# Finer-grained opening of the first layer: per-chunk modulation, smaller x loads, and split products for the first projection block

A Trainium2 kernel in Tile, reviewed for correctness before it was run.

## The reference

~~~python
import jax, jax.numpy as jnp
from jax import lax
import numpy as np
D_MODEL = 2048
BATCH = 1
SEQ = 256
DEPTH = 2
N_MIXERS = 2
N_FOX = (DEPTH + 1) // 2
N_SWA = DEPTH // 2
Q_BLOCK = 128
FOX_HEADS = 16
FOX_HEAD_DIM = D_MODEL // FOX_HEADS
FOX_WIDTH = FOX_HEADS * FOX_HEAD_DIM
SWA_HEAD_DIM = 64
SWA_Q_HEADS = D_MODEL // SWA_HEAD_DIM
SWA_KV_HEADS = SWA_Q_HEADS // 8
SWA_GROUP = SWA_Q_HEADS // SWA_KV_HEADS
SWA_WINDOW = 128
ROPE_THETA = 500000.0
ROPE_DIM = SWA_HEAD_DIM // 4
D_FF = 5632
CONV_WIDTH = 3
DEEPNORM_ALPHA = (2.0 * DEPTH) ** 0.25
DEEPNORM_BETA = (8.0 * DEPTH) ** -0.25
LN_EPS = 1e-5
ADA_SCALE = 0.2
MAX_POS_OFFSET = 4096
kernel_name = "hybrid_fox_swa_sink_convffn_deepnorm_adaln"
def layer_norm(x, g, b):
    xf = x.astype(jnp.float32)
    mu = jnp.mean(xf, axis=-1, keepdims=True)
    var = jnp.mean(jnp.square(xf - mu), axis=-1, keepdims=True)
    y = (xf - mu) * lax.rsqrt(var + LN_EPS)
    return (y * g.astype(jnp.float32) + b.astype(jnp.float32)).astype(x.dtype)
def rope_partial(t, pos):
    inv_freq = ROPE_THETA ** (-jnp.arange(0, ROPE_DIM, 2, dtype=jnp.float32) / ROPE_DIM)
    ang = pos.astype(jnp.float32)[..., None] * inv_freq
    cos = jnp.cos(ang)[:, :, None, :]
    sin = jnp.sin(ang)[:, :, None, :]
    tr = t[..., :ROPE_DIM].astype(jnp.float32)
    t1, t2 = tr[..., :ROPE_DIM // 2], tr[..., ROPE_DIM // 2:]
    rot = jnp.concatenate([t1 * cos - t2 * sin, t2 * cos + t1 * sin], axis=-1)
    return jnp.concatenate([rot.astype(t.dtype), t[..., ROPE_DIM:]], axis=-1)
def fox_attention(h, w_in, b_f, w_o):
    B, S, _ = h.shape
    H, dh = FOX_HEADS, FOX_HEAD_DIM
    proj = h @ w_in
    q = proj[..., :FOX_WIDTH].reshape(B, S, H, dh)
    k = proj[..., FOX_WIDTH:2 * FOX_WIDTH].reshape(B, S, H, dh)
    v = proj[..., 2 * FOX_WIDTH:3 * FOX_WIDTH].reshape(B, S, H, dh)
    f_logit = proj[..., 3 * FOX_WIDTH:] + b_f
    log_f = jax.nn.log_sigmoid(f_logit.astype(jnp.float32))
    cum = jnp.cumsum(log_f, axis=1).transpose(0, 2, 1)
    nb = S // Q_BLOCK
    q_blocks = q.reshape(B, nb, Q_BLOCK, H, dh).transpose(1, 0, 2, 3, 4)
    cq_blocks = cum.reshape(B, H, nb, Q_BLOCK).transpose(2, 0, 1, 3)
    key_pos = jnp.arange(S)
    scale = FOX_HEAD_DIM ** -0.5
    def one_block(args):
        qb, cqb, bi = args
        s = jnp.einsum('bqhd,bkhd->bhqk', qb, k).astype(jnp.float32) * scale
        s = s + cqb[..., None] - cum[:, :, None, :]
        q_pos = bi * Q_BLOCK + jnp.arange(Q_BLOCK)
        causal = key_pos[None, :] <= q_pos[:, None]
        s = jnp.where(causal, s, -jnp.inf)
        p = jax.nn.softmax(s, axis=-1).astype(v.dtype)
        return jnp.einsum('bhqk,bkhd->bqhd', p, v)
    o = lax.map(one_block, (q_blocks, cq_blocks, jnp.arange(nb)))
    o = o.transpose(1, 0, 2, 3, 4).reshape(B, S, FOX_WIDTH)
    return o @ w_o
def swa_attention(h, pos, w_in, sinks, w_o):
    B, S, _ = h.shape
    Hq, Hk, G, dh = SWA_Q_HEADS, SWA_KV_HEADS, SWA_GROUP, SWA_HEAD_DIM
    proj = h @ w_in
    q = proj[..., :Hq * dh].reshape(B, S, Hq, dh)
    k = proj[..., Hq * dh:(Hq + Hk) * dh].reshape(B, S, Hk, dh)
    v = proj[..., (Hq + Hk) * dh:].reshape(B, S, Hk, dh)
    q = rope_partial(q, pos)
    k = rope_partial(k, pos)
    nb = S // Q_BLOCK
    qb = q.reshape(B, nb, Q_BLOCK, Hk, G, dh)
    def band(t):
        tb = t.reshape(B, nb, Q_BLOCK, Hk, dh)
        prev = jnp.concatenate([jnp.zeros_like(tb[:, :1]), tb[:, :-1]], axis=1)
        return jnp.concatenate([prev, tb], axis=2)
    kb, vb = band(k), band(v)
    s = jnp.einsum('bnqhgd,bnkhd->bnhgqk', qb, kb).astype(jnp.float32) * (dh ** -0.5)
    qi = jnp.arange(Q_BLOCK)[:, None]
    kj = jnp.arange(2 * Q_BLOCK)[None, :]
    rel = qi + Q_BLOCK - kj
    key_abs = (jnp.arange(nb) * Q_BLOCK)[:, None] - Q_BLOCK + kj
    mask = (rel >= 0)[None] & (rel < SWA_WINDOW)[None] & (key_abs[:, None, :] >= 0)
    s = jnp.where(mask[None, :, None, None], s, -jnp.inf)
    sink = jnp.broadcast_to(sinks.astype(jnp.float32).reshape(1, 1, Hk, G, 1, 1), s.shape[:-1] + (1,))
    p = jax.nn.softmax(jnp.concatenate([s, sink], axis=-1), axis=-1)[..., :-1].astype(v.dtype)
    o = jnp.einsum('bnhgqk,bnkhd->bnqhgd', p, vb).reshape(B, S, Hq * dh)
    return o @ w_o
def conv_ffn(h, w_up, conv_w, conv_b, w_down):
    S = h.shape[1]
    u = h @ w_up
    up = jnp.pad(u, ((0, 0), (CONV_WIDTH - 1, 0), (0, 0)))
    u = sum(up[:, j:j + S] * conv_w[j] for j in range(CONV_WIDTH)) + conv_b
    g, val = u[..., :D_FF], u[..., D_FF:]
    return (jax.nn.silu(g) * val) @ w_down
def setup_inputs(seed: int = 0) -> dict:
    key = jax.random.key(seed)
    ks = jax.random.split(key, 20)
    f32 = jnp.float32
    n = lambda k, shape, s: (jax.random.normal(k, shape, f32) * s)
    D = D_MODEL
    x = n(ks[0], (BATCH, SEQ, D), 1.0)
    c = n(ks[1], (BATCH, D), 1.0)
    offset = jax.random.randint(ks[2], (BATCH, 1), 0, MAX_POS_OFFSET, dtype=jnp.int32)
    positions = (offset + jnp.arange(SEQ, dtype=jnp.int32)[None, :]).astype(jnp.int32)
    fox_w_in = n(ks[3], (N_FOX, D, 3 * FOX_WIDTH + FOX_HEADS), D ** -0.5)
    fox_b_f = n(ks[4], (N_FOX, FOX_HEADS), 0.1)
    fox_w_o = n(ks[5], (N_FOX, FOX_WIDTH, D), FOX_WIDTH ** -0.5 * DEEPNORM_BETA)
    swa_w_in = n(ks[6], (N_SWA, D, (SWA_Q_HEADS + 2 * SWA_KV_HEADS) * SWA_HEAD_DIM), D ** -0.5)
    swa_sinks = n(ks[7], (N_SWA, SWA_Q_HEADS), 0.5)
    swa_w_o = n(ks[8], (N_SWA, SWA_Q_HEADS * SWA_HEAD_DIM, D), (SWA_Q_HEADS * SWA_HEAD_DIM) ** -0.5 * DEEPNORM_BETA)
    ada_w = n(ks[9], (DEPTH, D, 6 * D), ADA_SCALE * D ** -0.5)
    ada_b = n(ks[10], (DEPTH, 6 * D), 0.02)
    ffn_w_up = n(ks[11], (DEPTH, D, 2 * D_FF), D ** -0.5)
    ffn_conv_w = n(ks[12], (DEPTH, CONV_WIDTH, 2 * D_FF), CONV_WIDTH ** -0.5)
    ffn_conv_b = n(ks[13], (DEPTH, 2 * D_FF), 0.02)
    ffn_w_down = n(ks[14], (DEPTH, D_FF, D), D_FF ** -0.5 * DEEPNORM_BETA)
    ln_mix_g = 1.0 + n(ks[15], (DEPTH, D), 0.02)
    ln_mix_b = n(ks[16], (DEPTH, D), 0.02)
    ln_ffn_g = 1.0 + n(ks[17], (DEPTH, D), 0.02)
    ln_ffn_b = n(ks[18], (DEPTH, D), 0.02)
    return {"x": x, "c": c, "positions": positions,
            "fox_w_in": fox_w_in, "fox_b_f": fox_b_f, "fox_w_o": fox_w_o,
            "swa_w_in": swa_w_in, "swa_sinks": swa_sinks, "swa_w_o": swa_w_o,
            "ada_w": ada_w, "ada_b": ada_b,
            "ffn_w_up": ffn_w_up, "ffn_conv_w": ffn_conv_w, "ffn_conv_b": ffn_conv_b, "ffn_w_down": ffn_w_down,
            "ln_mix_g": ln_mix_g, "ln_mix_b": ln_mix_b, "ln_ffn_g": ln_ffn_g, "ln_ffn_b": ln_ffn_b}
def reference(x, c, positions, fox_w_in, fox_b_f, fox_w_o, swa_w_in, swa_sinks, swa_w_o,
              ada_w, ada_b, ffn_w_up, ffn_conv_w, ffn_conv_b, ffn_w_down,
              ln_mix_g, ln_mix_b, ln_ffn_g, ln_ffn_b):
    c_act = jax.nn.silu(c)
    for i in range(DEPTH):
        mod = c_act @ ada_w[i] + ada_b[i]
        sh1, sc1, g1, sh2, sc2, g2 = jnp.split(mod[:, None, :], 6, axis=-1)
        h = x * (1.0 + sc1) + sh1
        j = i // N_MIXERS
        if i % N_MIXERS == 0:
            y = fox_attention(h, fox_w_in[j], fox_b_f[j], fox_w_o[j])
        else:
            y = swa_attention(h, positions, swa_w_in[j], swa_sinks[j], swa_w_o[j])
        x = layer_norm(DEEPNORM_ALPHA * x + (1.0 + g1) * y, ln_mix_g[i], ln_mix_b[i])
        h = x * (1.0 + sc2) + sh2
        y = conv_ffn(h, ffn_w_up[i], ffn_conv_w[i], ffn_conv_b[i], ffn_w_down[i])
        x = layer_norm(DEEPNORM_ALPHA * x + (1.0 + g2) * y, ln_ffn_g[i], ln_ffn_b[i])
    return x
_drawn_inputs = setup_inputs
def setup_inputs(seed=0):
    import zlib
    import numpy as np
    out = dict(_drawn_inputs(seed))
    spreads = {}
    factors = {'fox_b_f': 6.275, 'swa_sinks': 8.0, 'ada_b': 2.834, 'ffn_conv_b': 6.378}
    for name, (base, spread) in spreads.items():
        noise = np.random.default_rng([zlib.crc32(name.encode()), seed]).standard_normal(out[name].shape)
        drawn = base * np.exp(spread * noise) if base else spread * noise
        out[name] = __import__('jax').numpy.asarray(drawn.astype(out[name].dtype))
    for name, factor in factors.items():
        out[name] = (out[name] * factor).astype(out[name].dtype)
    return out
~~~

## The kernel before

This version passed the check below.

Parts that the change does not touch are left out, as marked.

~~~python
import math
from contextlib import ExitStack
import numpy as np
import concourse.bass as bass
import concourse.tile as tile
from concourse import mybir
from concourse._compat import with_exitstack
F32 = mybir.dt.float32
F32R = mybir.dt.float32r
I32 = mybir.dt.int32
AF = mybir.ActivationFunctionType
ALU = mybir.AluOpType
AX = mybir.AxisListType
P = 128
D = 2048
S = 256
NT = S // P
KC = D // P
DEPTH = 2
FH = 16
FW = 2048
SQ = 32
SKV = 4
SG = SQ // SKV
DH2 = 64
DFF = 5632
CW = 3
ALPHA = (2.0 * DEPTH) ** 0.25
EPS = 1e-5
ROPE_DIM = 16
ROPE_THETA = 500000.0
NEG = -1.0e30
WB = 512
UK = 4
@with_exitstack
def hybrid_trunk(ctx: ExitStack, tc: tile.TileContext, a: dict, out: bass.AP):
# ... lines 37 to 40 left out
    cst = ctx.enter_context(tc.tile_pool(name="cst", bufs=1))
    wp = ctx.enter_context(tc.tile_pool(name="wp", bufs=6))
    hl = ctx.enter_context(tc.tile_pool(name="hl", bufs=4))
    gp = ctx.enter_context(tc.tile_pool(name="gp", bufs=28))
    tp = ctx.enter_context(tc.tile_pool(name="tp", bufs=4))
    sp = ctx.enter_context(tc.tile_pool(name="sp", bufs=4))
    psp = ctx.enter_context(tc.tile_pool(name="psp", bufs=8, space=bass.MemoryType.PSUM))
    def wtile(name="w"):
        return wp.tile([P, UK, WB], F32, tag="w", name=name)
    def gtile(name="g"):
        return gp.tile([P, 2, S], F32R, tag="g", name=name)
    def ttile(name="t"):
        return tp.tile([P, 2 * S], F32, tag="t", name=name)
    def bank(name="sm"):
        return psp.tile([P, 512], F32, tag="ps", name=name)
    def w_banks():
        return [bank("ws").rearrange("p (a s) -> p a s", a=2) for _ in range(2)]
    def x_banks():
        return [bank("xs") for _ in range(NT)]
    def mm(o, lhsT, rhs, start=False, stop=False, **kw):
        return nc.tensor.matmul(o, lhsT, rhs, start=start, stop=stop, **kw)
    def pin(ins, on=True):
        if on:
            tc.keep_in_program_order(ins)
    def split(h, l, src):
        nc.scalar.copy(h, src)
        nc.vector.tensor_tensor(l, src, f32(h), op=ALU.subtract)
    def split_v(h, l, src):
        nc.vector.tensor_copy(h, src)
        nc.vector.tensor_tensor(l, src, f32(h), op=ALU.subtract)
    NADA = 6 * KC
    NF = 2 * DFF // P
    HR = ROPE_DIM // 2
    cb = cst.tile([P, D], F32, name="cb")
    nc.sync.dma_start(cb, a["c"][0].partition_broadcast(P))
    acol = cst.tile([P, DEPTH, NADA], F32, name="acol")
    nc.gpsimd.dma_start(acol, a["ada_b"])
    ones = ttile("ones")[:, :P]
    nc.gpsimd.memset(ones, 1.0)
    ident = cst.tile([P, P], F32, name="ident")
    nc.gpsimd.memset(ident, 0.0)
    nc.gpsimd.affine_select(out=ident, in_=ident, compare_op=ALU.not_equal, fill=1.0, base=0,
                            pattern=[[-1, P]], channel_multiplier=1)
    mask = cst.tile([P, 3, P], F32, name="mask")
# ... lines 85 to 89 left out
    sel = cst.tile([P, 2, FH], F32, name="sel")
# ... lines 91 to 95 left out
    x = cst.tile([P, NT, D], F32, name="x")
    nc.scalar.activation(cb, cb, AF.Silu)
    for v in (1, 4):
        c1 = acol[:, :, v * KC:(v + 2) * KC]
        nc.gpsimd.tensor_scalar_add(c1, c1, 1.0)
    onesr = cst.tile([P, P], F32R, name="onesr")
    nc.vector.tensor_copy(onesr, ones)
    lcol = cst.tile([P, 4, DEPTH, KC], F32, name="lcol")
    ccol = cst.tile([P, DEPTH, CW + 1, NF], F32, name="ccol")
    sink = cst.tile([P, SQ], F32, name="sink")
    nsink = cst.tile([P, SQ], F32, name="nsink")
    sint = cst.tile([P, NT, HR], F32, name="sint")
    cost = cst.tile([P, NT, HR], F32, name="cost")
    def columns():
        nc.gpsimd.dma_start(lcol, a["ln_col"])
        nc.gpsimd.dma_start(ccol, a["conv_col"])
        yield
    def rotary():
        nc.gpsimd.dma_start(sink, a["swa_sinks"][0].partition_broadcast(P))
        posr = cst.tile([P, NT], I32, name="posr")
        nc.gpsimd.dma_start(posr, a["positions"])
        for _ in range(3):
            yield
        nc.vector.tensor_scalar_mul(nsink, sink, -1.0)
        posc = cst.tile([P, NT], F32, name="posc")
        nc.vector.tensor_copy(posc, posr)
        inv = [float(np.float32(ROPE_THETA ** (-2.0 * i / ROPE_DIM))) for i in range(HR)]
        ang = cst.tile([P, NT, HR], F32, name="ang")
        for i in range(HR):
            nc.vector.tensor_scalar_mul(ang[:, :, i], posc, inv[i])
        nturn = cst.tile([P, NT, HR], F32, name="nturn")
        nint = cst.tile([P, NT, HR], I32, name="nint")
        nc.vector.tensor_scalar_mul(nturn, ang, 1.0 / (2.0 * math.pi))
        nc.vector.tensor_copy(nint, nturn)
        nc.vector.tensor_copy(nturn, nint)
        c1 = 6.28125
        c2 = float(np.float32(np.floor((2 * math.pi - c1) * 2 ** 21) / 2 ** 21))
        c3 = 2 * math.pi - c1 - c2
        for cc in (c1, c2, c3):
            nc.vector.scalar_tensor_tensor(ang, nturn, -cc, ang, op0=ALU.mult, op1=ALU.add)
        PI = float(np.nextafter(np.float32(math.pi), np.float32(0)))
        nc.vector.tensor_scalar(ang, ang, PI, -PI, op0=ALU.min, op1=ALU.max)
        nc.vector.scalar_tensor_tensor(nturn, ang, -1.0, ang, op0=ALU.mult, op1=ALU.max)
        nc.vector.tensor_scalar(nturn, nturn, -1.0, 0.5 * math.pi, op0=ALU.mult, op1=ALU.add)
        yield
        nc.scalar.activation(sint, ang, AF.Sin)
        nc.scalar.activation(cost, nturn, AF.Sin)
    feeds, post, work = [], [], []
    def then(fn, alone=False):
        if alone:
            lone.add(fn)
        work.append(fn)
        if len(work) == 1 and not ahead[0]:
            settle()
    ahead = [0]
    def settle(left=0):
        while work and (ahead[0] > left or not left):
            f = work.pop(0)
            rest(f, *work)
            f()
# ... lines 156 to 168 left out
    def defer(gen):
        post.append(gen)
    def run_post():
        for g in list(post):
# ... lines 173 to 178 left out
    def stream(wsrc, row0, col, ks, use, spare={}):
        ks, pend = list(ks), {}
        for kc in ks[::2]:
# ... lines 182 to 185 left out
            elif g % UK == 0 and kc + 2 in ks:
                W = wtile()
                pin(nc.sync.dma_start(W, src), False)
                w, pend[kc + 2] = W[:, :2], W[:, 2:]
            else:
                if halves:
                    w = halves.pop()
                else:
                    W = wtile()
                    w = W[:, :2]
                    halves.append(W[:, 2:])
                pin(nc.sync.dma_start(w, src[:, g % UK:g % UK + 2]), False)
            h, l = spare.get(kc) or (hl.tile([P, 2, WB], F32R, tag=n, name=n) for n in ("wh", "wl"))
            pin(nc.scalar.copy(h, w), False)
            def go(kc=kc, h=h, l=l):
                ahead[0] -= 1
                run_post()
                use(kc, h, l)
                if feeds:
                    feeds.pop(0)()
                tick()
            def residual_(w=w, h=h, l=l, go=go):
                pin(nc.vector.tensor_tensor(l, w, f32(h), op=ALU.subtract), behind[0] > 0)
                behind[0] -= 1
                del residuals[go]
            ahead[0] += 1
            weights.add(go)
            residuals[go] = residual_
            work.append(go)
            settle(2)
    def x_mm(ps, kc, h, l, stat, last, first=0, ts=range(NT)):
        for t in ts:
            for i in range(2):
                xh, xl = stat(kc + i, t)
                mm(ps[t], xh, h[:, i, :], start=kc + i == first)
                mm(ps[t], xh, l[:, i, :])
                mm(ps[t], xl, h[:, i, :], stop=kc + i == last)
    def x_mm_end(ps, stat, nk, n):
        kept = []
        def use(kc, h, l):
            end = kc >= nk - 2 * n
            x_mm(ps, kc, h, l, stat, nk - 1, ts=(0,) if end else range(NT))
            if end:
                kept.append((kc, h, l))
            if kc + 2 >= nk:
                for e in kept:
                    x_mm(ps, *e, stat, nk - 1, ts=(1,))
        return use
    def w_mm(ps, kc, h, l, last=KC - 1, first=0):
        for i in range(2):
            for f in range(4):
                o = ps[f // 2][:, f % 2, :]
                wh, wl = h[:, i, f * P:(f + 1) * P], l[:, i, f * P:(f + 1) * P]
                mm(o, wh, hH[:, kc + i, :], start=kc + i == first and f % 2 == 0, skip_group_check=True)
                mm(o, wh, hL[:, kc + i, :], skip_group_check=True)
                mm(o, wl, hH[:, kc + i, :], stop=kc + i == last, skip_group_check=True)
    def spares(nk):
        t = [hpad[:, 56 + i * 2 * WB:56 + (i + 1) * 2 * WB].rearrange("p (a f) -> p a f", a=2) for i in range(8)]
        return {nk - 16 + 2 * i: (t[2 * i], t[2 * i + 1]) for i in range(4)}
    def x_stationary(wsrc, col, k0, nk, stat, end=0):
        ps = x_banks()
        use = x_mm_end(ps, stat, nk, end) if end else lambda kc, h, l: x_mm(ps, kc, h, l, stat, nk - 1)
        stream(wsrc, k0, col, list(range(nk)), use, spares(nk) if end == 8 else {})
        return ps
    def w_stationary(wsrc, col):
        ps = w_banks()
        stream(wsrc, 0, col, list(range(KC)), lambda kc, h, l: w_mm(ps, kc, h, l))
        return ps
    bg = {"wait": [], "run": [], "n": 0, "at": 0, "gap": 1}
    def later(gens, lag=1):
        bg["wait"].extend((g, lag) for g in gens)
    def step():
        bg["n"] += 1
        for e in list(bg["run"]):
            e[1] += 1
            if e[1] % e[2] == 0 and next(e[0], bg) is bg:
                bg["run"].remove(e)
        if bg["wait"] and bg["n"] >= bg["at"]:
            g, lag = bg["wait"].pop(0)
            bg["at"] = bg["n"] + bg["gap"]
            if next(g, bg) is not bg:
                bg["run"].append([g, 0, lag])
    def drain():
        while bg["wait"] or bg["run"]:
            step()
    def tick():
        ada_tick()
        if not feeds:
            step()
    cols = {}
    gates = {}
    ada_list = [(0, 3), (0, 2), (0, 4), (0, 5), (1, 0), (1, 1), (1, 3), (1, 2), (1, 4), (1, 5)]
    ada = {"gen": None, "debt": 0.0, "rate": 0.0, "gate_free": True}
    def ada_column(l, v, k, cv):
        w = wtile("wa").rearrange("p a f -> p (a f)")
        pin(nc.sync.dma_start(w, a["ada_w"][l, v * KC + k]), False)
        return nc.vector.tensor_tensor_reduce(w, w, cb, 1.0, acol[:, l, v * KC + k:v * KC + k + 1],
                                              ALU.mult, ALU.add, cv[:, k:k + 1])
    def ada_vector(l, v):
        cv = cst.tile([P, KC], F32, tag=f"cv{v}", name="cv")
        for k in range(KC):
            pin(ada_column(l, v, k, cv), True)
            yield
        if v % 3 < 2:
            cols[l, v] = cv
            ada["held"] = v == 4
            return
        gh, gl = (sp.tile([P, KC], F32R, tag=n, bufs=1, name=n) for n in ("gh", "gl"))
        split_v(gh, gl, cv)
        while not ada["gate_free"]:
            yield
        ada["gate_free"] = False
        g = cst.tile([P, D], F32, tag="gate", name="gate")
        nd = D // WB
        diag, ps = {}, {}
        for j in range(nd + 2):
            if j > 1:
                nc.scalar.copy(g[:, (j - 2) * WB:(j - 1) * WB], ps.pop(j - 2))
            if 0 < j <= nd:
                ps[j - 1] = bank()
                for i, d in enumerate(diag.pop(j - 1)):
                    mm(ps[j - 1], onesr, d, start=i == 0, stop=i == 1)
            if j < nd:
                diag[j] = [gtile(n).rearrange("p a b -> p (a b)") for n in ("dh", "dl")]
                for d, c in zip(diag[j], (gh, gl)):
                    for q in range(WB // P):
                        k = j * (WB // P) + q
                        nc.scalar.mul(d[:, q * P:(q + 1) * P], ident, f32(c)[:, k:k + 1])
            ada["debt"] += 0.5
            yield
        gates[l, v] = g
    def ada_step():
        if ada["gen"] is None:
            if not ada_list or ada.get("held"):
                return
            ada["gen"] = ada_vector(*ada_list.pop(0))
        if next(ada["gen"], ada) is ada:
            ada["gen"] = None
    def ada_tick():
        ada["debt"] += ada["rate"]
        while ada["debt"] >= 1.0:
            ada["debt"] -= 1.0
            ada_step()
    def ada_need(l, v):
        while (l, v) not in cols and (l, v) not in gates:
            ada_step()
    hpad = cst.tile([P, 2 * KC * S + 64], F32R, name="hH")
    hH = hL = None
    def place(o):
        nonlocal hH, hL
        hH, hL = (hpad[:, o + a * KC * S:o + (a + 1) * KC * S].rearrange("p (k s) -> p k s", s=S) for a in range(2))
    place(20)
    def mod_turn(k, n=1):
        ps = [bank() for _ in range(n)]
        os = []
        for j in range(2):
            o = ps[j % n][:, j // n * S:(j // n + 1) * S]
            for t in range(NT):
                nc.tensor.transpose(o[:, t * P:(t + 1) * P], x[:, t, (k + j) * P:(k + j + 1) * P], ident)
            os.append(o)
        return os
    def mod_pair(G, B, k, ps, fast=False, keep=False, on_act=False):
        tmp = ttile()
        if fast:
            for j in range(2):
                o = tmp[:, j * S:(j + 1) * S]
                g, b = G[:, k + j:k + j + 1], B[:, k + j:k + j + 1]
                pin(nc.scalar.activation(hH[:, k + j, :], ps[j], AF.Identity, bias=b, scale=g), keep)
                nc.vector.tensor_scalar(o, ps[j], g, b, op0=ALU.mult, op1=ALU.add)
                nc.vector.tensor_tensor(hL[:, k + j, :], o, f32(hH[:, k + j, :]), op=ALU.subtract)
            return
        pin(nc.scalar.activation(tmp[:, :S], ps[0], AF.Identity, bias=B[:, k:k + 1], scale=G[:, k:k + 1]), keep)
        if on_act:
            pin(nc.scalar.activation(tmp[:, S:], ps[1], AF.Identity, bias=B[:, k + 1:k + 2], scale=G[:, k + 1:k + 2]), keep)
        else:
            nc.vector.tensor_scalar(tmp[:, S:], ps[1], G[:, k + 1:k + 2], B[:, k + 1:k + 2],
                                    op0=ALU.mult, op1=ALU.add)
        split(hH[:, k:k + 2, :], hL[:, k:k + 2, :], tmp.rearrange("p (j s) -> p j s", j=2))
    def hstat(kc, t):
        return hH[:, kc, t * P:(t + 1) * P], hL[:, kc, t * P:(t + 1) * P]
    def spin(o, n):
        for _ in range(n):
            pin(mm(o[:, :3 * P], ident, mask.rearrange("p a b -> p (a b)"), start=True, stop=True))
    def modulate(G, B, norm, o=None):
        def feed(k):
            if k % 4 == 0:
                norm(k // 4)
            mod_pair(G, B, k, mod_turn(k, 2), k < 4)
        feeds.extend([lambda k=k: feed(k) for k in range(0, KC, 2)])
        for _ in range(2):
            feeds.pop(0)()
        spin(o, 2)
    def opening(plan, proj, prep):
        for v in range(2):
            cols[0, v] = cst.tile([P, KC], F32, tag=f"cv{v}", name="cv")
        todos = [[(*it, part) for it in items for part in range(3)] for items in plan]
        for s_ in range(KC // 2):
            k0, todo = 2 * s_, todos[s_]
            n = len(todo)
            if s_ % 2 == 0:
                c = slice(k0 * P, (k0 + 4) * P)
                nc.sync.dma_start(x[:, :, c], a["x"][0][:, c].rearrange("(t p) d -> p t d", p=P))
            for i in range(4):
                ada_column(0, 1 - i % 2, k0 + i // 2, cols[0, 1 - i % 2])
                while todo and n - len(todo) < (i + 1) * n // 4:
                    proj(*todo.pop(0))
            for _ in range(min(2, len(todos[s_ + 1]))):
                proj(*todos[s_ + 1].pop(0))
            mod_pair(cols[0, 1], cols[0, 0], k0, mod_turn(k0, 2 if k0 == 0 else 1), k0 == 0, True, True)
        prep()
        then(lambda: ada.update(rate=0.8))
        for it in todos[KC // 2]:
            proj(*it)
    stats = cst.tile([P, NT, D // 512, nc.vector.BN_STATS_DIM], F32, name="stats")
    mhalf = cst.tile([P, 1], F32, name="mhalf")
    nc.gpsimd.memset(mhalf, -0.5)
    moments = [None] * NT
    def residual(ps, d, gate, last):
        for t in range(NT):
            tmp = ttile()
            nc.vector.tensor_tensor(tmp, ps[t], gate[:, d * 512:(d + 1) * 512], op=ALU.mult)
            xs = x[:, t, d * 512:(d + 1) * 512]
            nc.vector.tensor_tensor(xs, xs, tmp, op=ALU.add)
            if last:
                if t == 1 and d == D // 512 - 1:
                    mu, rs, nm = moments[0]
                    pin(nc.vector.scalar_tensor_tensor(nm, mu, -1.0, rs, op0=ALU.mult, op1=ALU.mult))
                nc.vector.bn_stats(stats[:, t, d, :], xs)
                if d == D // 512 - 1:
                    mv = sp.tile([P, 2], F32, tag="mv", name="mv")
                    nc.vector.bn_aggr(mv, stats[:, t].rearrange("p a b -> p (a b)"))
                    rs = sp.tile([P, 2], F32, tag="rs", name="rs")
# ... lines 418 to 421 left out
    def normalise(d):
        for t in range(NT):
            mu, rs, nm = moments[t]
            xs = x[:, t, d * 512:(d + 1) * 512]
            if t == 0:
                nc.scalar.activation(xs, xs, AF.Identity, scale=rs, bias=nm)
            else:
                nc.vector.tensor_scalar(xs, xs, mu, rs, op0=ALU.subtract, op1=ALU.mult)
    def ln_rows(name, l):
        rows = []
        for nm in ("_g", "_b"):
            w = wtile("ln")
            nc.sync.dma_start(w.rearrange("p a f -> p (a f)"), a[name + nm][l].partition_broadcast(P))
            rows.append([w[:, d, :] for d in range(UK)])
        return rows
    def affine(name, l, delay):
# ... lines 438 to 441 left out
        for d in range(D // 512):
            c = slice(d * 512, (d + 1) * 512)
            for t in range(NT):
                pin(nc.vector.scalar_tensor_tensor(x[:, t, c], x[:, t, c], ALPHA, gb[d], op0=ALU.mult, op1=ALU.mult))
                pin(nc.vector.scalar_tensor_tensor(x[:, t, c], bb[d], ALPHA, x[:, t, c], op0=ALU.mult, op1=ALU.add))
                yield
    def scaled():
        for d in range(D // 512):
            pin(nc.scalar.mul(x[:, :, d * 512:(d + 1) * 512], x[:, :, d * 512:(d + 1) * 512], ALPHA))
            yield
    def merged(l, v, lng, lnb, ll):
        sh, sc = cols[l, v], cols[l, v + 1]
        G = sp.tile([P, KC], F32, tag="G", bufs=1, name="G")
        B = sp.tile([P, KC], F32, tag="B", bufs=1, name="B")
# ... lines 456 to 459 left out
    REGS = ((0, P), (P, 3 * P))
    def exps(S_ps, nm, ss, nskc=None):
        pr = f32(gtile("pr")).rearrange("p a b -> p (a b)")[:, :3 * P]
        for r, (b, e) in enumerate(REGS):
            mk = mask[:, 2:3, :] if r == 0 else (mask[:, 0::2, :] if nskc is None else mask[:, 1:3, :])
            nc.vector.tensor_tensor_reduce(pr[:, b:e].rearrange("p (a k) -> p a k", k=P),
                                           S_ps[:, b:e].rearrange("p (a k) -> p a k", k=P), mk, -1.0,
                                           -NEG if nskc is None else nskc, ALU.add, ALU.min, nm[:, r:r + 1])
        for r, (b, e) in enumerate(REGS):
            nc.scalar.activation(pr[:, b:e], pr[:, b:e], AF.Exp, bias=nm[:, r:r + 1], scale=-1.0,
                                 accum_out=ss[:, r:r + 1])
        return pr
    def probs(S_ps):
        nm, ss = (sp.tile([P, 2, 2], F32, tag=n, name=n)[:, 0, :] for n in ("nm", "ss"))
# ... lines 474 to 478 left out
    def attend(scores, outputs):
        sps = bank("S")
        scores(sps)
        yield
# ... lines 483 to 487 left out
    def turned(pr):
        tps = bank("T")
        for b in range(3):
            nc.tensor.transpose(tps[:, b * P:(b + 1) * P], pr[:, b * P:(b + 1) * P], ident)
        pT = f32(gtile("pT")).rearrange("p a b -> p (a b)")[:, :3 * P]
        nc.scalar.copy(pT, tps[:, :3 * P])
        return pT
    AV = ((0, 0, 2 * P), (P, 2 * P, 3 * P))
# ... lines 496 to 500 left out
    def out_proj(oT, full, w_o, l):
        def stat(kc, t):
            while kc not in full:
                step()
            return oT[kc][0][:, t * P:(t + 1) * P], oT[kc][1][:, t * P:(t + 1) * P]
        ps = {d: x_banks() for d in range(2)}
        def part(d, ks):
            use = x_mm_end(ps[d], stat, KC, 2) if d == D // WB - 1 else                 lambda kc, h, l_: x_mm(ps[d], kc, h, l_, stat, KC - 1)
            stream(w_o, 0, d * WB, ks, use)
# ... lines 510 to 522 left out
    def fox(l, j):
        w_in, w_o = a["fox_w_in"][j], a["fox_w_o"][j]
        scale = float(P) ** -0.5
        A0, Bm = cst.tile([P, S], F32, name="A0"), gtile("Bm")[:, 0, :]
        bfc = cst.tile([P, 1], F32, name="bfc")
# ... lines 528 to 542 left out
        def forget():
            lg = bank("lg")
            for kc in range(KC):
                wh, wl = fh[kc // 4][:, kc % 4, :], fl[kc // 4][:, kc % 4, :]
                mm(lg[:, :S], wh, hH[:, kc, :], start=kc == 0)
                mm(lg[:, :S], wh, hL[:, kc, :])
                mm(lg[:, :S], wl, hH[:, kc, :], stop=kc == KC - 1)
            yield
            ze, cc = ttile("ze"), ttile("cc")
            z, e, cum = ze[:, :S], ze[:, S:], cc[:, :S]
            nc.vector.tensor_scalar_add(z, lg[:, :S], bfc)
            nc.vector.scalar_tensor_tensor(e, z, -1.0, z, op0=ALU.mult, op1=ALU.max)
            nc.scalar.activation(e, e, AF.Exp, scale=-1.0)
            nc.scalar.activation(e, e, AF.Ln, bias=1.0)
            yield
            nc.vector.scalar_tensor_tensor(z, z, 0.0, e, op0=ALU.min, op1=ALU.subtract)
            nc.gpsimd.memset(e, 1.0)
            nc.vector.tensor_tensor_scan(cum, e, z, 0.0, op0=ALU.mult, op1=ALU.add)
            cH = gtile("cH")[:, 0, :]
            nc.vector.tensor_copy(cH, cum)
            nc.vector.tensor_tensor(z, cum, f32(cH), op=ALU.subtract)
            nc.gpsimd.memset(A0, 0.0)
            nc.gpsimd.memset(f32(Bm), 1.0)
# ... lines 566 to 568 left out
            nc.vector.tensor_scalar_mul(Bm[32:32 + FH, :], z[32:32 + FH, :], -1.0)
            ready.append(True)
        ready = []
        oT, full = {}, set()
        olds = {}
        def evac_v(ps, V, then, old):
            for t in range(NT):
                v = f32(gtile("v")).rearrange("p a b -> p (a b)")
                if old:
                    nc.vector.tensor_tensor(v, ps[t], old[t], op=ALU.add)
                else:
                    nc.scalar.copy(v, ps[t])
                V.append(v)
                yield
            if old and old is next(iter(olds.values()))[2]:
                ada["gate_free"] = True
            later(then, 2)
        def evac_qk(ps, part, qk, old):
            for b in range(2):
                src = ps[b]
                if old:
                    src = ttile("sum").rearrange("p (a s) -> p a s", a=2)
                    nc.vector.tensor_tensor(src, ps[b], old[b].rearrange("p (a s) -> p a s", a=2), op=ALU.add)
                th, tl = gtile("qh"), gtile("ql")
                if part == 0:
                    nc.scalar.mul(th, src, scale)
                    nc.vector.scalar_tensor_tensor(tl, src, scale, f32(th), op0=ALU.mult, op1=ALU.subtract)
                else:
                    split(th, tl, src)
                qk.append((th, tl))
                yield
        def head(blk, hh, q, k, V):
            h = blk * 4 + hh
            assert ready
            qh, ql = (i[:, hh % 2, :] for i in q[hh // 2])
            kh, kl = (i[:, hh % 2, :] for i in k[hh // 2])
            A = gtile("A")[:, 0, :]
            if True:
                nc.scalar.activation(A, A0, AF.Identity, scale=sel[:, 0, h:h + 1], bias=sel[:, 1, h:h + 1])
            else:
                nc.vector.tensor_scalar(A, A0, sel[:, 0, h:h + 1], sel[:, 1, h:h + 1],
                                        op0=ALU.mult, op1=ALU.add)
            yield
            def scores(sps):
                for r in range(2):
                    o = sps[:, r * P:(r + 1) * P + r * P]
                    qs = slice(r * P, (r + 1) * P)
                    ks = slice(0, (r + 1) * P)
                    mm(o, A[:, qs], Bm[:, ks], start=True, skip_group_check=True)
                    mm(o, qh[:, qs], kh[:, ks], skip_group_check=True)
                    mm(o, qh[:, qs], kl[:, ks], skip_group_check=True)
                    mm(o, ql[:, qs], kh[:, ks], stop=True, skip_group_check=True)
            def outputs(pT):
                ops = bank("o")
                for b, (d0, s0, s1) in enumerate(AV):
                    mm(ops[:, d0:S], V[b][:, hs], pT[:, s0:s1], start=b == 0, stop=b == 1, skip_group_check=True)
                oT[h] = o_tile(h)
                full.add(h)
                split(*oT[h], ops[:, :S])
            hs = slice(hh * P, (hh + 1) * P)
            yield from attend(scores, outputs)
        TC = KC // 2
        plan = [[], [(2, 0), (1, 0)], [(1, 1)], [(1, 2), (3, 0), (3, 1)], [(3, 2), (3, 3)], [(3, 4), (0, 0), (0, 1)],
                [(0, 2), (0, 3), (0, 4)], [(0, 5), (0, 6)], [(0, 7)]]
        done, banks, old = {}, {}, olds
        last = {}
        for items in plan:
            for blk, k2 in items:
                last[blk] = 2 * k2 + 1
        final = plan[-1][-1][0]
        def keep(blk, part):
            ps = banks[blk][part]
            if not old and part == 0:
                gt = cst.tile([P, D], F32, tag="gate", name="gpart")
                room.extend(gt[:, i * 512:(i + 1) * 512] for i in range(D // 512))
                ada["gate_free"] = False
            g = [room.pop(0) if room else f32(gtile("part")).rearrange("p a b -> p (a b)") for _ in range(2)]
            old.setdefault(blk, []).append(g)
            for gi, pi in zip(g, ps):
                pin(nc.scalar.copy(gi, pi if part == 2 else pi.rearrange("p a s -> p (a s)")))
        room = []
        def first_block(blk, k2, part):
            ps = banks.setdefault(blk, [None] * 3)
            k = 2 * k2
            if not done.get((blk, part)):
                then(lambda: ps.__setitem__(part, (w_banks, w_banks, x_banks)[part]()))
            def use(kc, h, l):
                if part < 2:
                    w_mm(ps[part], kc, h, l, last[blk])
                else:
                    x_mm(ps[part], kc, h, l, hstat, last[blk])
            stream(w_in, 0, part * FW + blk * WB, [k, k + 1], use)
            done[blk, part] = k + 2
            if blk != final and k + 1 == last[blk]:
                then(lambda: keep(blk, part))
        opening(plan, first_block, prep)
        settle()
        later([forget(), columns(), rotary(), scaled()])
        for blk, rate in zip((0, 2, 1, 3), (0.8, 0.8, 0.75, 0.7)):
            then(lambda rate=rate: ada.update(rate=rate))
            q, k, V = [], [], []
            n = done.get((blk, 0), 0)
            def more(part, banks_, mul):
                if n == KC:
                    return banks[blk][part]
                ps = banks_()
                stream(w_in, 0, part * FW + blk * WB, list(range(n, KC)), lambda kc, h, l: mul(ps, kc, h, l, n))
                return ps
            o = old.get(blk, [None] * 3)
            wm = lambda ps, kc, h, l, n: w_mm(ps, kc, h, l, first=n)
            pq = more(0, w_banks, wm)
            then(lambda ps=pq, q=q, o=o: defer(evac_qk(ps, 0, q, o[0])))
            pk = more(1, w_banks, wm)
            then(lambda ps=pk, k=k, o=o: defer(evac_qk(ps, 1, k, o[1])))
            pv = more(2, x_banks, lambda ps, kc, h, l, n: x_mm(ps, kc, h, l, hstat, KC - 1, first=n))
            then(lambda ps=pv, V=V, o=o, hs=[head(blk, hh, q, k, V) for hh in range(4)]: defer(evac_v(ps, V, hs, o[2])))
        out_proj(oT, full, w_o, l)
    def rope(t, buf, nh):
        t1, t2, t3 = (tp.tile([P, SG, HR], F32, tag=n, bufs=1, name=n)[:, :nh, :] for n in ("r1", "r2", "r3"))
# ... lines 688 to 693 left out
        nc.vector.tensor_tensor(a2, a2, cs, op=ALU.mult)
        nc.vector.tensor_tensor(a1, t3, t2, op=ALU.subtract)
        nc.vector.tensor_tensor(a2, a2, t1, op=ALU.add)
    def swa(l, j):
        w_in, w_o = a["swa_w_in"][j], a["swa_w_o"][j]
        KOFF = SQ * DH2
        kT = [[gtile("kT") for _ in range(SKV // 2)] for _ in range(2)]
        Vg = f32(gtile("V"))
        V = [Vg[:, t, :] for t in range(NT)]
        oT, full = {}, set()
        def evac_kv(t, ps):
            kv = ttile("kv")
            nc.scalar.copy(kv, ps)
            kk = kv[:, 0:SKV * DH2].rearrange("p (h d) -> p h d", d=DH2)
            rope(t, kk, SKV)
            kd = ttile("kd")
            kdv = kd.rearrange("p (h u d) -> p h u d", u=2, d=DH2)
            for dup in range(2):
# ... lines 712 to 714 left out
            nc.scalar.copy(V[t], kv[:, v0:])
            kp = bank("kp")
            for h in range(SKV):
                nc.tensor.transpose(kp[:, h * P:(h + 1) * P], kd[:, h * P:(h + 1) * P], ident)
            kpv = kp.rearrange("p (h s) -> p h s", s=P)
            yield
# ... lines 721 to 723 left out
        def evac_q(g, ps):
            qs_ = []
            for t in range(NT):
                qb = ttile("qb")
                nc.scalar.mul(qb, ps[t], DH2 ** -0.5)
                rope(t, qb.rearrange("p (h d) -> p h d", d=DH2), SG)
                qs_.append(qb)
            yield
            for n in range(SG // 4):
                qp = bank("qp")
                for j in range(2):
                    for t in range(NT):
                        nc.tensor.transpose(qp[:, (2 * j + t) * P:(2 * j + t + 1) * P],
                                            qs_[t][:, (2 * n + j) * P:(2 * n + j + 1) * P], ident)
                th, tl = gtile("qT"), gtile("qL")
                split(th, tl, qp.rearrange("p (j s) -> p j s", j=2))
                later([pair(g, 2 * n + j, (th[:, j, :], tl[:, j, :])) for j in range(2)])
                yield
        def pair(g, n, q):
            h = g * SG + 2 * n
            qh, ql = q
            kh, kl = (kT[i][g // 2][:, g % 2, :] for i in range(2))
            rows = [slice(i * DH2, (i + 1) * DH2) for i in range(2)]
            sps = [bank("S") for _ in range(2)]
            for r in range(2):
                qs, ks = slice(r * P, (r + 1) * P), slice(0, (r + 1) * P)
                for m, (qx, kx) in enumerate(((qh, kh), (qh, kl), (ql, kh))):
                    for o, rr in zip(sps, rows):
                        mm(o[:, r * P:(r + 1) * P + r * P], qx[rr, qs], kx[rr, ks], start=m == 0, stop=m == 2,
                           skip_group_check=True)
            yield
            nm, ss, es = (sp.tile([P, 2, 2], F32, tag=n_, name=n_) for n_ in ("nm", "ss", "es"))
            prs, pTs = [], []
            for i in range(2):
                prs.append(exps(sps[i], nm[:, i, :], ss[:, i, :], nsink[:, h + i:h + i + 1]))
                yield
            nc.vector.tensor_tensor(es, nm, sink[:, h:h + 2].rearrange("p (i o) -> p i o", o=1).broadcast_to([P, 2, 2]),
                                    op=ALU.add)
            nc.scalar.activation(es, es, AF.Exp)
# ... lines 763 to 794 left out
    def conv_ffn(l):
        w_up, w_dn = a["ffn_w_up"][l], a["ffn_w_down"][l]
        NB = DFF // WB
        cw = lambda j, f: ccol[:, l, j, f:f + 1]
        def conv(pf, f):
            u = tp.tile([P, S], F32, tag="u", bufs=3, name="u")
# ... lines 801 to 827 left out
        for si, (b0, b1) in enumerate(sbs):
            gT = []
            then(lambda: ada.update(rate=(0.32, 0.2)[l]))
            for b in range(b0, b1):
# ... lines 832 to 835 left out
                then(lambda ps=ps, b=b, sil=sil, gT=gT: defer(evac(ps, DFF // P + b * 4, gated(sil, gT))))
            def stat(kc, t, gT=gT):
                while kc >= len(gT):
                    run_post()
# ... lines 840 to 897 left out
def kernel(**inputs):
# ... lines 899 to 905 left out
    for name, v in laid_out({n: _np.asarray(v) for n, v in inputs.items()}).items():
        v = _np.ascontiguousarray(v)
        arrays[f"in_{name}_dram"] = v
        args[name] = nc.dram_tensor(f"in_{name}_dram", v.shape, _mybir.dt.from_np(v.dtype),
                                    kind="ExternalInput").ap()
    out = nc.dram_tensor("out_0_dram", (1, S, D), F32, kind="ExternalOutput").ap()
# ... lines 912 to 916 left out
~~~

## The change

The change shortens the start of the first layer, so that TensorE can begin as soon as the first 128-column chunk of `x` is modulated. `mod_one` handles chunks 0 and 1 separately, each right after its two ada columns, and `x` arrives in 256-column pieces. The first planned projection block issues its chunk-0 products for all three parts first, and queues the chunk-1 products in `second` until part 2 is reached. The change also pins two rotary instructions in program order and clears the ada debt when a vector had to be forced.

~~~diff
--- before.py
+++ after.py
@@ -115,11 +115,11 @@
         posr = cst.tile([P, NT], I32, name="posr")
         nc.gpsimd.dma_start(posr, a["positions"])
         for _ in range(3):
             yield
-        nc.vector.tensor_scalar_mul(nsink, sink, -1.0)
+        pin(nc.vector.tensor_scalar_mul(nsink, sink, -1.0))
         posc = cst.tile([P, NT], F32, name="posc")
-        nc.vector.tensor_copy(posc, posr)
+        pin(nc.vector.tensor_copy(posc, posr))
         inv = [float(np.float32(ROPE_THETA ** (-2.0 * i / ROPE_DIM))) for i in range(HR)]
         ang = cst.tile([P, NT, HR], F32, name="ang")
         for i in range(HR):
             nc.vector.tensor_scalar_mul(ang[:, :, i], posc, inv[i])
@@ -212,11 +212,11 @@
             weights.add(go)
             residuals[go] = residual_
             work.append(go)
             settle(2)
-    def x_mm(ps, kc, h, l, stat, last, first=0, ts=range(NT)):
+    def x_mm(ps, kc, h, l, stat, last, first=0, ts=range(NT), js=range(2)):
         for t in ts:
-            for i in range(2):
+            for i in js:
                 xh, xl = stat(kc + i, t)
                 mm(ps[t], xh, h[:, i, :], start=kc + i == first)
                 mm(ps[t], xh, l[:, i, :])
                 mm(ps[t], xl, h[:, i, :], stop=kc + i == last)
@@ -230,10 +230,10 @@
             if kc + 2 >= nk:
                 for e in kept:
                     x_mm(ps, *e, stat, nk - 1, ts=(1,))
         return use
-    def w_mm(ps, kc, h, l, last=KC - 1, first=0):
-        for i in range(2):
+    def w_mm(ps, kc, h, l, last=KC - 1, first=0, js=range(2)):
+        for i in js:
             for f in range(4):
                 o = ps[f // 2][:, f % 2, :]
                 wh, wl = h[:, i, f * P:(f + 1) * P], l[:, i, f * P:(f + 1) * P]
                 mm(o, wh, hH[:, kc + i, :], start=kc + i == first and f % 2 == 0, skip_group_check=True)
@@ -328,8 +328,9 @@
             ada_step()
     def ada_need(l, v):
         while (l, v) not in cols and (l, v) not in gates:
             ada_step()
+            ada["debt"] = 0.0
     hpad = cst.tile([P, 2 * KC * S + 64], F32R, name="hH")
     hH = hL = None
     def place(o):
         nonlocal hH, hL
@@ -360,8 +361,16 @@
         else:
             nc.vector.tensor_scalar(tmp[:, S:], ps[1], G[:, k + 1:k + 2], B[:, k + 1:k + 2],
                                     op0=ALU.mult, op1=ALU.add)
         split(hH[:, k:k + 2, :], hL[:, k:k + 2, :], tmp.rearrange("p (j s) -> p j s", j=2))
+    def mod_one(G, B, k):
+        ps, t = bank()[:, :S], ttile()[:, :S]
+        for j in range(NT):
+            nc.tensor.transpose(ps[:, j * P:(j + 1) * P], x[:, j, k * P:(k + 1) * P], ident)
+        g, b = G[:, k:k + 1], B[:, k:k + 1]
+        nc.scalar.activation(hH[:, k, :], ps, AF.Identity, bias=b, scale=g)
+        nc.scalar.activation(t, ps, AF.Identity, bias=b, scale=g)
+        nc.vector.tensor_tensor(hL[:, k, :], t, f32(hH[:, k, :]), op=ALU.subtract)
     def hstat(kc, t):
         return hH[:, kc, t * P:(t + 1) * P], hL[:, kc, t * P:(t + 1) * P]
     def spin(o, n):
         for _ in range(n):
@@ -381,18 +390,24 @@
         todos = [[(*it, part) for it in items for part in range(3)] for items in plan]
         for s_ in range(KC // 2):
             k0, todo = 2 * s_, todos[s_]
             n = len(todo)
-            if s_ % 2 == 0:
-                c = slice(k0 * P, (k0 + 4) * P)
-                nc.sync.dma_start(x[:, :, c], a["x"][0][:, c].rearrange("(t p) d -> p t d", p=P))
             for i in range(4):
                 ada_column(0, 1 - i % 2, k0 + i // 2, cols[0, 1 - i % 2])
+                if i == 1:
+                    c = slice(k0 * P, (k0 + 2) * P)
+                    nc.sync.dma_start(x[:, :, c], a["x"][0][:, c].rearrange("(t p) d -> p t d", p=P))
                 while todo and n - len(todo) < (i + 1) * n // 4:
                     proj(*todo.pop(0))
-            for _ in range(min(2, len(todos[s_ + 1]))):
-                proj(*todos[s_ + 1].pop(0))
-            mod_pair(cols[0, 1], cols[0, 0], k0, mod_turn(k0, 2 if k0 == 0 else 1), k0 == 0, True, True)
+                if s_ == 0 and i > 0:
+                    if i < 3:
+                        proj(*todos[1].pop(0))
+                    if i % 2:
+                        mod_one(cols[0, 1], cols[0, 0], i // 2)
+            if s_ > 0:
+                for _ in range(min(2, len(todos[s_ + 1]))):
+                    proj(*todos[s_ + 1].pop(0))
+                mod_pair(cols[0, 1], cols[0, 0], k0, mod_turn(k0), False, True, True)
         prep()
         then(lambda: ada.update(rate=0.8))
         for it in todos[KC // 2]:
             proj(*it)
@@ -645,19 +660,27 @@
             g = [room.pop(0) if room else f32(gtile("part")).rearrange("p a b -> p (a b)") for _ in range(2)]
             old.setdefault(blk, []).append(g)
             for gi, pi in zip(g, ps):
                 pin(nc.scalar.copy(gi, pi if part == 2 else pi.rearrange("p a s -> p (a s)")))
-        room = []
+        room, second = [], []
         def first_block(blk, k2, part):
             ps = banks.setdefault(blk, [None] * 3)
             k = 2 * k2
             if not done.get((blk, part)):
                 then(lambda: ps.__setitem__(part, (w_banks, w_banks, x_banks)[part]()))
+            def products(kc, h, l, js=range(2)):
+                if part < 2:
+                    w_mm(ps[part], kc, h, l, last[blk], js=js)
+                else:
+                    x_mm(ps[part], kc, h, l, hstat, last[blk], js=js)
             def use(kc, h, l):
-                if part < 2:
-                    w_mm(ps[part], kc, h, l, last[blk])
-                else:
-                    x_mm(ps[part], kc, h, l, hstat, last[blk])
+                if (blk, k2) != plan[1][0]:
+                    return products(kc, h, l)
+                products(kc, h, l, (0,))
+                second.append(lambda: products(kc, h, l, (1,)))
+                if part == 2:
+                    for f in second:
+                        f()
             stream(w_in, 0, part * FW + blk * WB, [k, k + 1], use)
             done[blk, part] = k + 2
             if blk != final and k + 1 == last[blk]:
                 then(lambda: keep(blk, part))
~~~

## The check

The check is the build for the chip, then a run in the instruction-level simulator with its race detector on. The run must end, and the outputs must be finite and agree with the reference within bounds. The ways it can end:

A. it passes
B. a data race: two accesses to the same memory (SBUF, PSUM or DRAM) that nothing orders, a PSUM bank conflict among them
C. a semaphore race: a wait that different increments can meet, or an increment or clear that is not ordered with a wait and can change what the wait sees
D. deadlock or hang: instructions wait on each other for ever, whether the build finds the cycle, the simulator stops, or the run times out
E. NaN or inf turns up in an output or on the way
F. wrong values: finite, but they differ from the reference by more than the check allows
G. a read of memory that was never written or still holds another tile's data, or an access out of bounds
H. the build refuses the kernel: no space, an operand or instruction that the hardware rules do not allow, or a check of the builder such as low-precision accumulation
I. the chip stops the program with an error

## The review, before the run

**Order of products and evacuation for block 2 (least trusted).**
- `plan[1][0]` is `(2, 0)`, and block 2 appears nowhere else in the plan, so `last[2]` is 1. For each of its three parts `k + 1 == last[blk]` holds, and `first_block` queues `then(lambda: keep(blk, part))` directly behind that part's `go`.
- `work` is a FIFO. With `go1..go3` for parts 0 to 2, it holds go1, keep(2,0), bank set-up 1, go2, keep(2,1), bank set-up 2, go3, keep(2,2).
- `settle(2)` pops while more than two groups are ahead. Issuing (2,0,2) runs go1. Issuing (1,0,0) runs keep(2,0), the set-up and go2. Issuing (1,0,1) runs keep(2,1), the set-up and go3.
- go1 and go2 now emit only `products(kc, h, l, (0,))`. Their chunk-1 products wait in `second`, which go3 flushes under `if part == 2`. That comes after keep(2,0) and keep(2,1) have been traced.
- Tile orders what was traced: `nc.scalar.copy(gi, pi ...)` reads the bank, then the late matmuls add to it. The ordering is clean, but the copy lacks chunk 1, and nobody reads those banks again.
- `done[2, part]` is 2, so the later `more` streams `range(2, KC)`. `evac_qk` adds `old[b]`, the incomplete copy.
- The q and k of heads 8 to 11 therefore lose 128 of 2048 contraction rows. Part 2 is complete, because keep(2,2) follows go3.

**Size of the error.** One sixteenth of the contraction is about 25% relative error in q and k. Scores have a standard deviation near 1, so they move by about 0.35. With the forget gate's short window, these four heads' outputs change by perhaps 20%. After `w_o`, the residual and the layer norm, that is a few percent of x, far above the three-term split's error. All values stay finite.

**Weight slots.** `hl` has four slots per tag. The fifth h tile, (1,0,1), is written in the trace before go3 reads the first tile again. Its copy waits at most for those matmuls. They need chunk 1 of hH/hL, l1 and keep(2,0), all traced earlier, and none needs the fifth tile. h6 likewise waits at most for part 1's late products, which need keep(2,1), traced earlier. There is no cycle.

**PSUM.** Parts 0 to 2 hold six banks together, and the two `mod_one` banks are free by then, so the next two banks fit in eight. Later banks wait for part 0's late products, which depend on nothing later.

**Accumulation flags.** `start` fires at `kc + i == first` and `f % 2 == 0`, once per bank, before the other half's first write. Chunk 1 has no start, so splitting `js` keeps the rule on the PSUM page of the Trainium skill that a start clears a whole bank's written bits. keep(2,0) reads before the group's `stop`. That page allows a synchronised read of a partial sum, and these matmuls carry `skip_group_check=True`.

**mod_one.** At i = 1 both columns for chunk 0 exist, and at i = 3 both for chunk 1. The `x` DMA is traced at i = 1, before the transposes. The tile covers 256 of the bank's columns, all written. hH and hL are written before any `go` reads them. Safe.

**x loads.** Eight pieces of `(k0 + 2) * P` cover 16 chunks exactly. Safe.

**Todo counts.** Step 0 takes two of six items from `todos[1]`, as before, and step 1 takes the other four. Safe.

**Pins and debt.** The pinned rotary operations wait only for DMAs issued three yields earlier. Clearing the debt only delays background steps, and `ada_need` still forces what is needed. Safe.

Chances: A 4%, B 1%, C 1%, D 4%, E 1%, F 83%, G 3%, H 3%, I 0%.

Forecast: F

## The result

The version gave wrong values.

~~~text
output 0 (1, 256, 2048): relative error 2.346e-02 (under 2e-2 is asked for); farthest at (0, 183, 82): 0.06786460429430008 for 0.23879839479923248
~~~

## Why

**The fault.** For the first planned block, the change delays half of the products but leaves the evacuation of the banks where it was. The new `use` does this when `(blk, k2)` equals `plan[1][0]`, which is `(2, 0)`:

- `products(kc, h, l, (0,))` issues the products of chunk 0 at once.
- `second.append(lambda: products(kc, h, l, (1,)))` stores the products of chunk 1.
- The stored work is issued only under `if part == 2`.

`first_block` still ends with `then(lambda: keep(blk, part))` for each part. Block 2 occurs once in the plan, so `last[2]` is 1 and `k + 1 == last[blk]` holds for all three parts.

**Order of events.** Let go1, go2 and go3 be the `go` functions of parts 0, 1 and 2 of block 2. `work` is taken with `work.pop(0)`, so it is first in, first out.

1. Step 0 queues go1, keep(2,0), the bank set-up of part 1, go2 and keep(2,1). `ahead[0]` is 2, so `settle(2)` runs none of them.
2. Step 1 streams (2,0,2). `ahead[0]` becomes 3 and go1 runs. It emits chunk 0 of part 0 only.
3. Streaming (1,0,0) runs keep(2,0), the set-up and go2. keep(2,0) copies banks that hold chunk 0 alone.
4. Streaming (1,0,1) runs keep(2,1), the set-up and go3. keep(2,1) makes the same incomplete copy for part 1. Only then does go3 flush `second`.

Tile orders accesses as they were traced, so the late matmuls wait for the copies. Their sums land in banks that nobody reads again. keep(2,2) follows go3, so part 2 is complete.

Later, `done[2, part]` is 2, so `more` streams only `range(2, KC)`. `evac_qk` adds `old[b]`, the incomplete copy. The q and k of heads 8 to 11 therefore lack chunk 1, which is 128 of the 2048 contraction rows.

**The message.** One sixteenth of the contraction is missing, which gives a relative error of about √(1/16) = 0.25 in q and k of four of the 16 heads. Only those four heads carry it, and `w_o` and the residual mix them with sound values, so a smaller share reaches the output. The values stay finite, and 2.346e-02 against 2e-2 is consistent with that, though no step of the dilution was measured. No read is unordered, no memory is unwritten, and the matmuls of `w_mm` carry `skip_group_check=True`, so no other check objects.

**Repair.** None is shown. The smallest one lets `use` always do `products(kc, h, l)`, as the version before did. One that keeps the split holds the copies back (both not run):

~~~python
if blk != final and k + 1 == last[blk]:
    if (blk, k2) != plan[1][0]:
        then(lambda: keep(blk, part))
    elif part == 2:
        for p in range(3):
            then(lambda p=p: keep(blk, p))
~~~

All three copies then come after the flush in go3, and `old[2]` still fills in the order 0, 1, 2. By reading, that cures the values.

**Lines without a part in it, by reading.** These are the `pin` calls in `rotary`, `ada["debt"] = 0.0`, `mod_one`, the smaller `x` loads and the `js` arguments themselves.

**Not settled.** No run isolates block 2 or compares intermediate values. The step from 0.25 in q and k to 2.346e-02 at the output is an estimate. The location (0, 183, 82) points to no particular head, because later projections mix all heads.

## On a chip

The fault would do the same harm on a chip: the dependencies that Tile derives put the copies before the late matmuls, so q and k of heads 8 to 11 come out wrong every time. The PSUM page of the Trainium skill allows a synchronised read of a partial sum in mid-group, so no error would be expected to warn of it. This rests on the code and that page; no chip run is shown.

## The review in hindsight

The review was right in letter and cause. The deciding step was to write out the `work` queue and follow `settle(2)` stream by stream. That placed keep(2,0) and keep(2,1) before the flush in go3. It then followed the lost sum to its reader: `more` resumes at chunk 2 and `evac_qk` adds the short copy. It also saw that Tile's ordering makes this a clean wrong value and not a race.

One real flaw lies in the size argument. It called the error "far above the three-term split's error", but what matters is the bound of the check, which was not printed then. It estimated "a few percent of x" after the first layer norm and did not carry that to the final output. The measured error exceeds the bound by a factor of only about 1.17, so the margin was thinner than the 4% for a pass suggests.

## What to carry to other kernels

When products of an accumulation are postponed, find every copy of that bank and check that it is queued behind the last postponed product. A scheduler that orders accesses as traced makes a too-early copy race-free, and a synchronised mid-group read raises nothing where all the matmuls of the group carry `skip_group_check=True`, as here, so here the values alone showed it. Write the work queue out item by item for the special case. Then carry the missing share of the sum through to the output, because here a lost sixteenth in q and k of four of 16 heads came to only 2.346e-02 against a bound of 2e-2.
